# A change to a kernel

A Trainium2 kernel in raw Bass. Each change is traced through the code before it is run; then its result is given, and at the end why.

## The inputs

From the reference program:

~~~python
D_MODEL = 1024
BATCH = 1
SEQ = 256
DEPTH = 1
N_MEM = 256
EPS = 1e-6
MLSTM_HEADS = 4
MLSTM_HEAD_DIM = D_MODEL // MLSTM_HEADS
MLSTM_DIM = MLSTM_HEADS * MLSTM_HEAD_DIM
MLSTM_CHUNK = 128
CONV_WIDTH = 4
SGU_GROUPS = 8
SGU_GROUP_DIM = D_MODEL // SGU_GROUPS
SGU_DIM = SGU_GROUPS * SGU_GROUP_DIM
SGU_CHUNK = 128
N_BRANCH = 2
IN_WIDTHS = (2 * MLSTM_DIM, MLSTM_DIM, MLSTM_DIM, MLSTM_HEADS, MLSTM_HEADS, SGU_DIM, SGU_DIM, N_BRANCH * D_MODEL)
IN_DIM = sum(IN_WIDTHS)
SPLIT_POINTS = tuple(int(s) for s in np.cumsum(IN_WIDTHS)[:-1])
XATTN_HEADS = 4
XATTN_HEAD_DIM = D_MODEL // XATTN_HEADS
XATTN_DIM = XATTN_HEADS * XATTN_HEAD_DIM
MOE_GROUPS = 4
EXPERTS_PER_GROUP = 8
N_EXPERTS = MOE_GROUPS * EXPERTS_PER_GROUP
MOE_TOPK = 2
EXPERT_FF = D_MODEL // 2
MOE_BLOCK = 128
GRID_W = 64
CTX_LEN = 256
D_HYENA = 512
HYENA_ORDER = 2
FILTER_EMB = 33
FILTER_WIDTH = 64
FILTER_TARGET = 1e-2
FAST_DECAY_PCT = 0.3
SLOW_DECAY_PCT = 1.5
N_HEADS = 4
HEAD_DIM = 64
def setup_inputs(seed=0):
    out = dict(first_inputs(seed))
    for name, value in second_inputs(seed + 1).items():
        if name != "x":
            out[name + "_2"] = value
    return out
def setup_inputs(seed=0):
    import zlib
    import numpy as np
    out = dict(_drawn_inputs(seed))
    spreads = {}
    factors = {'norm_mix_g': 3.42,
     'b_gate': 8.0,
     'conv_b': 48.899,
     'mh_norm_g': 4.691,
     'sgu_norm_g': 5.064,
     'b_s': 4.104,
     'norm_x_g': 7.07,
     'norm_mem_g': 8.0,
     'b_rg': 64.0,
     'b_re': 37.744,
     'norm_f_g': 8.532,
     'b_ada_2': 3.325,
     'g_mix_post_2': 34.407,
     'g_ffn_pre_2': 2.725,
     'g_ffn_post_2': 36.074,
     'hy_conv_b_2': 28.69,
     'hy_f_b1_2': 18.183,
     'hy_f_b2_2': 19.125,
     'hy_f_b3_2': 4.639,
     'hy_f_freq_2': 25.343,
     'lambda_q1_2': 3.177,
     'lambda_k1_2': 170.824,
     'att_subln_g_2': 39.624,
     'norm_moe_g': 8.0,
     'w_rg': 3.051,
     'w_re': 3.004,
     'w1': 2.82,
     'g_mix_pre_2': 2.772,
     'hy_f_w1_2': 3.161,
     'hy_f_w2_2': 2.89,
     'hy_f_w3_2': 3.025,
     'lambda_q2_2': 8.0,
     'lambda_k2_2': 64.0}
    for name, (base, spread) in spreads.items():
        noise = np.random.default_rng([zlib.crc32(name.encode()), seed]).standard_normal(out[name].shape)
        drawn = base * np.exp(spread * noise) if base else spread * noise
        out[name] = __import__('jax').numpy.asarray(drawn.astype(out[name].dtype))
    for name, factor in factors.items():
        out[name] = (out[name] * factor).astype(out[name].dtype)
    return out
~~~

## The kernel

This version passes the check below. Parts that the changes do not touch are left out, as marked.

~~~python
from collections import deque
from contextlib import ExitStack
import concourse.bass as bass
from concourse import mybir
ALU = mybir.AluOpType
ACT = mybir.ActivationFunctionType
AX_X = mybir.AxisListType.X
F32 = mybir.dt.float32
F32R = mybir.dt.float32r
I32 = mybir.dt.int32
P = 128
D = 1024
KD = D // P
N = 256
NT = N // P
EPS = 1e-6
H = 4
DH = D // H
SG = 8
# ... lines 20 to 25 left out
DHY = 512
# ... lines 27 to 29 left out
R = 5
# ... lines 31 to 37 left out
SHEET1 = [("norm_mix_g", 8), ("norm_x_g", 8), ("norm_mem_g", 8), ("conv_w", 64),
# ... lines 39 to 43 left out
    for name, rows in sheet:
# ... lines 45 to 47 left out
S1, S1_ROWS = spans(SHEET1)
S2, S2_ROWS = spans(SHEET2)
def weight_units(w):
    def cols(a, c0, n=512):
        return a[:, c0:c0 + n].rearrange("(k p) n -> p k n", p=P)
    units = []
# ... lines 54 to 56 left out
        add(name, (lambda u, k=view.shape[1], n=view.shape[2]: u[:, 0:k * n].rearrange("p (k n) -> p k n", k=k), view))
# ... lines 58 to 81 left out
    before = len(units)
# ... lines 83 to 102 left out
def two_blocks(nc, w, out):
    units, N_BEFORE = weight_units(w)
    SLOT, AT, PARTS_UP_TO, LAST_THERE, landed = {}, [], [], [], [0] * (R + 1)
    turns = [0]
    for i, (name, parts) in enumerate(units):
        SLOT[name] = i
        if i < N_BEFORE:
            AT.append(i % R)
        elif name == "hT":
            AT.append((N_BEFORE + R - 1) % R)
# ... lines 113 to 119 stand in the diff
        def sb(name, shape, dt=F32):
            return ctx.enter_context(nc.sbuf_tensor(name, shape, dt))
        def sem(name):
            return ctx.enter_context(nc.semaphore(name))
        def both(name, shape):
            with ExitStack() as given_back:
                plain = given_back.enter_context(nc.sbuf_tensor(name, shape, F32))
            return plain, sb(f"{name}_parts", shape, F32R)
        ring, ring_parts = both("ring", [P, R + 1, 4096])
        x = sb("x", [P, NT, D])
        arena, arena_parts = both("arena", [P, 16384])
        actT, actT_parts = both("actT", [P, KD, N])
        rows = sb("rows", [P, 4, D])
        ident = sb("ident", [P, P])
        ones = sb("ones", [P, P])
        before = sb("before", [P, P])
        upto = sb("upto", [P, P])
        late = sb("late", [P, P])
        slots = sb("slots", [P, C])
        eps = sb("eps", [P, 1])
        sheet = sb("sheet", [P, P])
# ... lines 141 to 143 left out
        stat = sb("stat", [P, 64])
        msq = sb("msq", [P, 24, 2])
# ... lines 146 to 152 left out
        pick = sb("pick", [P, 2])
# ... lines 154 to 162 left out
        def tiles(o, t, n):
            return arena[:, o:o + t * n].rearrange("p (t n) -> p t n", t=t)
        qkT = tiles(0, 16, N)
        hq = arena[:, 0:2048].rearrange("p (h t n) -> p h t n", h=H, t=NT)
        wsT = tiles(2048, SG, P)
        V = tiles(4096, NT, D)
        OG = tiles(6144, NT, D)
        U = tiles(8192, NT, D)
        SV = tiles(10240, NT, D)
        G = tiles(12288, NT, 2 * D)
        COMB = tiles(12288, NT, D)
        combT = tiles(10240, KD, N)
        hat0 = tiles(12288, NT, D)
        E = work[:, 0:384]
        PR = work[:, 384:768]
        memhat = tiles(4096, NT, D)
# ... lines 179 to 209 left out
        UT = tiles(9216, NT, 3 * DHY)
# ... lines 211 to 213 left out
        Z = tiles(3072, NT, DHY)
# ... lines 215 to 224 left out
        def high_place(p):
            return ring_parts[:, p // 4, 1024 * (p % 4):1024 * (p % 4 + 1)]
# ... lines 227 to 234 stand in the diff
        hT_plain = ring[:, hT_place, KD * N:2 * KD * N].rearrange("p (k n) -> p k n", k=KD)
        zT_parts = split_tiles(0, 1024, 4)
        oT_parts = split_tiles(10240, 11264, 4)
        comb2T_parts = split_tiles(7168, 9216)
        ff_plain = tiles(12288, KD, N)
        ff_parts = split_tiles(2048, 12288)
# ... lines 241 to 260 left out
        bank_full = [sem(f"bank_full{b}") for b in range(8)]
        part_read = sem("part_read")
        high_ready, low_ready = sem("high_ready"), sem("low_ready")
        act_high, act_low = sem("act_high"), sem("act_low")
        hidden_high, hidden_low = sem("hidden_high"), sem("hidden_low")
# ... lines 266 to 271 stand in the diff
                     "comb2_ready comb_ready consts count_ready gmoe_in ctx_in decay_cols dexp dmax down filt_arg "
# ... lines 273 to 279 stand in the diff
                "sel", "gate", "gathered", "gated", "upped", "turned", "down", "scattered",
                "xg", "gt", "h13", "sil", "hid", "y0", "y1", "low0", "low1", "acc")}
            m["loaded"] = [sem(f"{tag}_loaded{r}") for r in range(R + 1)]
# ... lines 283 to 286 left out
        def moe_slot(u):
            n = ORDER.index(u)
            return R if n == R - 1 else (N_BEFORE + min(n, R - 1)) % R
# ... lines 290 to 307 left out
            def did(ins, on=None, hold=True):
                which, value = on if isinstance(on, tuple) else (chain if on is None else on, None)
                ins.then_inc(which, 1)
                if value is None:
                    value = count[id(which)] = count.get(id(which), 0) + 1
                if hold:
                    eng.wait_ge(which, value)
# ... lines 315 to 319 left out
        def full(eng, name):
            b, n = JOB[name]
            eng.wait_ge(bank_full[b], n + 1)
            return PS[b]
        def emptied(eng, *names):
            for name in names:
                b, n = JOB[name]
                eng.wait_ge(bank_free[b], n + 1)
        def jobs_of(tag, a, b=None, between="_"):
            return [f"{tag}{i}" for i in range(a)] if b is None else [f"{tag}{i}{between}{j}" for i in range(a) for j in range(b)]
        def free(name):
            return bank_free[JOB[name][0]], JOB[name][1] + 1
        @block.tensor
        def _(pe):
# ... lines 334 to 410 left out
            def split_product(name, acts, jobs, kn=KD, between=None):
                for q in range(4):
                    if between is not None:
                        between(q)
                    split_quarter(name, q, acts, jobs, kn)
            def token_jobs(tag):
# ... lines 417 to 424 stand in the diff
                    if hats is not None:
                        pe.wait_ge(s["norm_hat"], hats + t + 1)
                    for g in range(src.shape[2] // 512):
                        ps = take(names[n])
                        for j in range(4):
                            mm = pe.transpose(ps[:, j * P:(j + 1) * P], src[:, t, (4 * g + j) * P:(4 * g + j + 1) * P], ident[:])
                        give(names[n], mm)
                        n += 1
# ... lines 433 to 438 left out
            def feature_major(tag, acts, wts, kn, n_chunks):
                for c in range(0, n_chunks, 2):
                    ps = take(f"{tag}_{c // 2}")
                    for j in range(2):
                        for k in range(kn):
                            mm = pe.matmul(ps[:, j * N:(j + 1) * N], wts[:, k, (c + j) * P:(c + j + 1) * P], acts[:, k, :],
# ... lines 445 to 454 stand in the diff
                    pe.wait_ge(s["pick_ready"], 1)
                wts = unit(f"ada{j}", KD, 512)
                ps = take(f"adaA{j}")
                for k in range(KD):
                    g = k % 4
                    mm = pe.matmul(ps[32 * g:32 * g + 32, :], scT[:, k, :], wts[:, k, :], start=(k < 4), stop=(k >= 4),
                                   skip_group_check=True)
                give(f"adaA{j}", mm)
                used()
            def ada_sum(j):
                emptied(pe, f"adaA{j}")
                ps = take(f"adaB{j}")
                parts = ada_parts(j)
                if j in (4, 5, 10, 11):
                    mm = pe.matmul(ps[:], pick[:, 0:1].broadcast_to([P, P]), parts, start=True, stop=True)
                else:
# ... lines 471 to 480 stand in the diff
                    for t in range(NT):
                        for k in range(KD):
                            mm = pe.matmul(ps[:, t * 2 * H:(t + 1) * 2 * H], actT[:, k, t * P:(t + 1) * P], wif[:, k, :],
# ... lines 484 to 536 left out
            split_tokens("u0", "in8", mix_parts)
            weighted(2)
            scores(3)
            split_tokens("u1", "in9", mix_parts)
            weighted(3)
            for j in range(2):
                split_tokens(f"sv{j}", f"in{10 + j}", mix_parts)
            for j in range(4):
# ... lines 545 to 550 stand in the diff
                for j in range(4):
# ... lines 552 to 557 stand in the diff
                for i in range(2):
                    ps = take(f"mx{t}{i}")
                    for j in range(4):
# ... lines 561 to 575 stand in the diff
            turn([f"combT{i}" for i in range(4)], COMB)
            pe.wait_ge(s["filt_in"], 16 * 6)
            ps = take("f1")
            give("f1", pe.matmul(ps[0:64, 0:N], fw1, featT, start=True, stop=True))
            emptied(pe, *jobs_of("combT", 4))
            def by_tile(tag, lhs, wts, kn, t):
                for j in range(2):
                    token_major(f"{tag}{j}", lhs, wts[j], kn, (t,))
                    if t == NT - 1 and f"{tag}{j}" in SLOT:
# ... lines 585 to 664 left out
            pe.wait_ge(s["wroute_in"], 64)
# ... lines 666 to 707 left out
            def up(n, j):
# ... lines 709 to 715 left out
                mm.then_inc(moe["upped"], 1)
# ... lines 717 to 785 left out
            pe.wait_ge(act_low, 16)
# ... lines 787 to 804 left out
            def half_of_features(q):
                if q in (0, 2):
                    pe.wait_ge(act_low, 18 + q)
            for j in range(3):
                split_product(f"p{j}", hT_parts, [(f"hy{j}_{c}", [(i * N, N, None, (2 * c + i) * P) for i in range(2)]) for c in range(2)],
                              between=half_of_features if j == 0 else None)
# ... lines 811 to 917 left out
            pe.wait_ge(act_low, 22)
# ... lines 919 to 929 left out
            pe.wait_ge(act_low, 24)
# ... lines 931 to 954 left out
            for j in range(2):
                take(f"mo{j}_0")
                for q in range(4):
                    quarter_high(f"mo{j}", q)
                    if j == 0 and q in (0, 2):
                        pe.wait_ge(act_low, 25 + q // 2)
# ... lines 961 to 968 left out
            pe.wait_ge(act_low, 28)
# ... lines 970 to 980 left out
            for j in range(EARLY):
                take(f"gut{j}_0")
                for q in range(4):
                    quarter_high(f"gu{j}", q)
                    if j == 0 and q in (0, 2):
                        pe.wait_ge(act_low, 29 + q // 2)
                    first_units(0, q, j, HIGH_WEIGHTS)
            turn([f"fT{i}" for i in range(4)], hat1, hats=12, tiles_of=(1,))
            for j in range(EARLY):
# ... lines 990 to 994 left out
                for q in range(4):
                    if j == 0 and q in (0, 2):
                        pe.wait_ge(act_low, 31 + q // 2)
# ... lines 998 to 1044 left out
        def _(dve):
            did = chained(dve, dve_chain)
            inverses, lows, act_lows = [0], [0], [0]
            def split_low(count=4):
                for _ in range(count):
                    n = lows[0]
                    lows[0] += 1
                    if n < len(SPLIT):
                        src, low, high = quarter(n)
                        dve.wait_ge(high_ready, n + 1)
                        dve.tensor_tensor(low, src, high, ALU.subtract).then_inc(low_ready, 1)
            def split_activations(parts, plain=actT, which=range(4)):
                for i in which:
                    act_lows[0] += 1
                    dve.wait_ge(act_high, act_lows[0])
                    dve.tensor_tensor(eighth(i, parts[1]), eighth(i, plain), eighth(i, parts[0]), ALU.subtract).then_inc(act_low, 1)
            def split_banks(names, parts, places):
                for name, place in zip(names, places):
# ... lines 1063 to 1067 left out
                    dve.sem_inc(act_low, 1)
            def inverse_rms():
                n = inverses[0]
                inverses[0] += 1
                dve.wait_ge(s["norm_rms"], n + 1)
                did(dve.reciprocal(msq[:, n, 1:2], msq[:, n, 0:1]))
                return msq[:, n, 1:2]
            def hat(dst, src, tiles_of=range(NT), by_place=False):
                for t in tiles_of:
                    inv = inverse_rms()
                    if by_place:
                        did(dve.tensor_scalar(dst[:, t, :].rearrange("p (k q) -> p k q", k=KD),
                                              src[:, t, :].rearrange("p (q k) -> p k q", k=KD), inv, None, ALU.mult), s["norm_hat"])
                    else:
                        did(dve.tensor_scalar(dst[:, t, :], src[:, t, :], inv, None, ALU.mult), s["norm_hat"])
            def turned_by_gain(names, dst, gain, which=range(4)):
                for i in which:
                    name = names[i]
                    t, g = divmod(i, 2)
                    ps = full(dve, name)
                    did(dve.tensor_tensor(dst[:, 4 * g:4 * g + 4, t * P:(t + 1) * P], ps[:].rearrange("p (k n) -> p k n", k=4),
                                          gain[:, 4 * g:4 * g + 4].unsqueeze(2).broadcast_to([P, 4, P]), ALU.mult),
                        free(name), hold=False)
            def col1(name):
                o, n = S1[name]
                return cols1[:, o:o + n]
            def col2(name):
# ... lines 1095 to 1108 stand in the diff
                name = f"qk{j // 2}_{j % 2}"
                ps = full(dve, name)
                for sh in range(4):
                    for i in range(2):
                        c = 2 * j + i
                        src, dst = ps[:, i * N:(i + 1) * N], qkT[:, c, :]
                        if sh == 0:
                            did(dve.tensor_scalar(dst, src, cw[:, 3, c:c + 1], cb[:, c:c + 1], ALU.mult, ALU.add), hold=(i == 1))
# ... lines 1117 to 1160 left out
            def head(h):
                for t in range(NT):
# ... lines 1163 to 1169 left out
                    did(dve.tensor_scalar(den, den, stat[:, 24 + t * H + h:25 + t * H + h], None, ALU.max))
                    did(dve.reciprocal(stat[:, 57:58], den))
                    did(dve.tensor_scalar(hq[:, h, t, :], ps[:, 0:DH], stat[:, 57:58], None, ALU.mult), free(name))
# ... lines 1173 to 1175 left out
                    head(h - 1)
                split_low()
            head(H - 1)
# ... lines 1179 to 1225 stand in the diff
                if j in (4, 5, 10, 11):
                    row = rows[:, 1 if j < 6 else 2, (j % 2) * 512:(j % 2 + 1) * 512]
                    did(dve.tensor_tensor(row, ps[:], row, ALU.add), free(name))
                else:
# ... lines 1230 to 1235 stand in the diff
            def turned_modulated(names, dst, i, o, who, which=range(4)):
                for n in which:
# ... lines 1238 to 1240 left out
                    for j in range(4):
                        k = 4 * g + j
# ... lines 1243 to 1255 stand in the diff
            for i in range(4):
                if i % 2 == 0:
                    split_low()
                nm = f"xk{i // 2}_{i % 2}"
# ... lines 1260 to 1305 left out
            for h in range(H):
                ps = full(dve, f"xs{h}")
                did(dve.tensor_reduce(stat[:, 8:10], ps[:].rearrange("p (t n) -> p t n", t=2), AX_X, ALU.max))
                did(dve.tensor_scalar(stat[:, 10:12], stat[:, 8:10], -(DH ** -0.5), None, ALU.mult), s["xmax"])
                dve.wait_ge(s["xexp"], 2 * (h + 1))
# ... lines 1311 to 1370 left out
            dve.wait_ge(s["wroute_in"], 64)
# ... lines 1372 to 1483 left out
            for t in range(NT):
                inv = inverse_rms()
# ... lines 1486 to 1508 left out
            def convolve3(j):
                name = f"hy{j // 2}_{j % 2}"
                ps = full(dve, name)
                for i in range(2):
                    c = 2 * j + i
                    src, dst = ps[:, i * N:(i + 1) * N], uT[:, c, :]
# ... lines 1515 to 1546 left out
            def gated_on(o):
                for t in range(NT):
                    emptied(dve, f"utok{t}{o + 1}")
                    ps = full(dve, f"conv{o}{t}")
                    src = (Z if o else UT)[:, t, 0:DHY]
# ... lines 1552 to 1642 left out
            def post(tag, t, row, dst):
                inv = inverse_rms()
# ... lines 1645 to 1649 left out
                    did(dve.tensor_tensor(x[:, t, c], x[:, t, c], dst[:, t, c], ALU.add), s["x_new"], hold=False)
# ... lines 1651 to 1664 left out
            def first_hidden(j, t):
                name = f"gut{j}_{t}"
                dve.wait_ge(s["gut_silu"], NT * j + t + 1)
# ... lines 1668 to 1703 left out
        def _(act):
            did = chained(act, act_chain)
            norms, highs = [0], [0]
            def split_high(count=4):
                for _ in range(count):
                    n = highs[0]
                    highs[0] += 1
# ... lines 1711 to 1717 stand in the diff
                            act.wait_ge(*UNIT_END[SLOT["hT"]])
                        elif before_it is not None:
                            act.wait_ge(*PART_END[before_it])
                        act.activation(high, src, ACT.Copy).then_inc(high_ready, 1)
            def split_activations(names, parts, plain=actT, which=range(4)):
                for i in which:
                    emptied(act, names[i])
                    act.activation(eighth(i, parts[0]), eighth(i, plain), ACT.Copy).then_inc(act_high, 1)
            def split_banks(names, parts, places):
                for name, place in zip(names, places):
                    ps = full(act, name)
                    act.activation(parts[0][place], ps[:].rearrange("p (k n) -> p k n", k=4), ACT.Copy).then_inc(act_high, 1)
            def rms(src, dst, tiles_of=range(NT)):
                for t in tiles_of:
                    n = norms[0]
                    norms[0] += 1
                    did(act.activation(dst[:, t, :], src[:, t, :], ACT.Square, accum_out=msq[:, n, 0:1]))
                    did(act.activation(msq[:, n, 0:1], msq[:, n, 0:1], ACT.Sqrt, scale=1.0 / src.shape[2], bias=eps[:, 0:1]), s["norm_rms"])
            def rms_of_banks(tag, t, junk):
                n = norms[0]
                norms[0] += 1
                sums = stat[:, 2 * t:2 * t + 2]
                for half in range(2):
                    ps = full(act, f"{tag}{half}_{t}")
# ... lines 1742 to 1752 stand in the diff
                did(act.activation(scT[:, :, i], cols1[:, o:o + k], ACT.Silu), s["silu_c"])
            lrow = rows[0:H, 3, 3 * N:4 * N]
            split_high(6)
            for j in range(8):
                if j == 3:
                    ps = full(act, "iftok")
                    did(act.activation(stat[:, 8:24], ps[:, 0:16], ACT.Copy), free("iftok"))
# ... lines 1760 to 1792 left out
            split_high()
            gated(0, "u", U, ACT.Gelu_apprx_tanh)
            decay_weights(3)
            split_high()
            gated(1, "u", U, ACT.Gelu_apprx_tanh)
            split_high()
            full(act, f"s{H - 1}")
            split_activations([f"mixT{i}" for i in range(4)], gate_parts)
# ... lines 1801 to 1817 stand in the diff
                    did(act.activation(g, g, ACT.Sigmoid), s["G_ready"], hold=False)
            def ada(j):
                if j not in (0, 1, 4, 5, 7, 8):
                    full(act, f"adaB{j - 2}")
                ps = full(act, f"adaA{j}")
# ... lines 1823 to 1835 stand in the diff
                    ps = full(act, nm)
                    did(act.activation(V2[:, t, j * 512:(j + 1) * 512], ps[:], ACT.Copy), free(nm))
# ... lines 1838 to 1841 left out
            for t in range(NT):
                emptied(act, f"out0_{t}", f"out1_{t}")
                rms(x, hat2, (t,))
# ... lines 1845 to 1853 left out
            for h in range(H):
                act.wait_ge(s["xmax"], h + 1)
# ... lines 1856 to 1931 left out
            for t in range(NT):
                act.wait_ge(s["x_new"], t + 1)
# ... lines 1934 to 2033 left out
            act.wait_ge(s["x_new"], 4)
# ... lines 2035 to 2040 left out
            act.wait_ge(s["x_new"], 6)
# ... lines 2042 to 2077 left out
        def _(pool):
            did = chained(pool, pool_chain)
            pool.memset(eps[:], EPS).then_inc(s["consts"], 1)
# ... lines 2081 to 2094 left out
            pool.memset(stat[:, :], 0.0).then_inc(s["consts"], 1)
# ... lines 2096 to 2099 left out
            pool.dma_start(rows[:, 0, :], w["mh_norm_g"].broadcast_to([P, D])).then_inc(s["rows1_in"], 16)
            pool.dma_start(rows[:, 1, :], w["sgu_norm_g"].broadcast_to([P, D])).then_inc(s["rows1_in"], 16)
            emptied(pool, "sheet1")
            for name, n in SHEET2:
                o = S2[name][0]
                src = w[name]
                if name == "b_ada_2":
                    src = src[0].rearrange("(r p) -> r p", p=P)
                elif name == "b_s":
                    src = src[0]
                elif name == "hy_conv_w_2":
                    src = src[0].rearrange("w (r p) -> (w r) p", p=P)
                else:
                    src = src[0].rearrange("(r p) -> r p", p=P)
                pool.dma_start(sheet[o:o + n, :], src).then_inc(s["sheet2_in"], 16)
# ... lines 2115 to 2117 left out
            emptied(pool, "ifcols")
            for i in range(2):
# ... lines 2120 to 2125 stand in the diff
            pool.dma_start(fw2, w["hy_f_w2_2"][0]).then_inc(s["filt_in"], 16)
            for i, nm in enumerate(("hy_f_b1_2", "hy_f_b2_2", "hy_f_freq_2")):
                pool.dma_start(fcol[:, i:i + 1], w[nm][0].rearrange("(p a) -> p a", a=1)).then_inc(s["filt_in"], 16)
            pool.dma_start(gmoe[:], w["norm_moe_g"][0].rearrange("(p k) -> p k", p=P)).then_inc(s["gmoe_in"], 16)
            pool.dma_start(wroute[:, :, 0:NG], w["w_rg"][0].rearrange("(p k) n -> p k n", p=P)).then_inc(s["wroute_in"], 16)
# ... lines 2131 to 2138 stand in the diff
            pool.dma_start(rows[:, 2, :], w["b_ada_2"][:, 5 * D:6 * D].broadcast_to([P, D])).then_inc(s["rows2_in"], 16)
            pool.dma_start(rows[:, 3, :], w["g_mix_post_2"].broadcast_to([P, D])).then_inc(s["rows2_in"], 16)
            for i, nm in enumerate(("lambda_q1_2", "lambda_k1_2", "lambda_q2_2", "lambda_k2_2")):
                pool.dma_start(lam[:, i, :], w[nm].broadcast_to([P, 64])).then_inc(s["lam_in"], 16)
            pool.dma_start(subg[:], w["att_subln_g_2"].broadcast_to([P, DV])).then_inc(s["lam_in"], 16)
# ... lines 2144 to 2149 left out
            emptied(pool, *jobs_of("f3_", 2, 4, ""))
            pool.dma_start(ctxt, w["ctx_2"][0].rearrange("(t p) n -> p t n", p=P)).then_inc(s["ctx_in"], 16)
            pool.wait_ge(s["rows_g"], 1)
            pool.dma_start(rows[:, 3, :], w["hy_bias_2"].rearrange("a o n -> a (o n)").broadcast_to([P, D])).then_inc(s["rowsh_in"], 16)
            emptied(pool, *jobs_of("xout", 2, 2))
            did(pool.iota(rt[:, 704:736], [[1, NE]], base=0, channel_multiplier=0, allow_small_or_imprecise_dtypes=True), s["order_ready"])
            pool.wait_ge(s["Z_ready"], 4)
# ... lines 2157 to 2178 stand in the diff
                    j, q = divmod(u, 3)
                    nm = ("w1", "w3", "w2")[q]
                    before_unit(u)
                    src = w[nm][0, bass.ds(2 * pair + j, 1)].rearrange("a (p k) n -> p (a k) n", p=P)
                    sp.dma_start(ring[:, moe_slot(u), :].rearrange("p (k n) -> p k n", n=src.shape[2]), src)\
                      .then_inc(moe["loaded"][u], 16)
            def computed(n):
                def wait(u):
                    if u % 3 == 2:
                        sp.wait_ge(moe["down"], 2 * n + 2)
                    else:
                        sp.wait_ge(moe["upped"], 2 * n + u // 3 + 1)
                return wait
            def set_free(u):
                if moe_slot(u) == R:
                    sp.wait_ge(*PART_END[last_split])
                else:
                    sp.wait_ge(*UNIT_END[N_BEFORE + min(ORDER.index(u), R - 1) - R])
# ... lines 2197 to 2200 left out
            sp.wait_ge(s["count_ready"], 1)
            most = sp.value_load(count_i[0:1, 0:1], min_val=0, max_val=N)
            with sp.If(most > C):
# ... lines 2204 to 2206 left out
                sp.wait_ge(moe["upped"], NE * PASSES)
                sp.wait_ge(moe["down"], NE * PASSES)
# ... lines 2209 to 2214 left out
            for t in range(NT):
                for half in range(2):
                    c = slice(half * 512, (half + 1) * 512)
                    sp.wait_ge(s["x_new"], 6 + 2 * t + half + 1)
                    sp.dma_start(out[0, t * P:(t + 1) * P, c], x[:, t, c]).then_inc(s["out_stored"], 16)
            sp.wait_ge(s["out_stored"], 32 * NT)
# ... lines 2221 to 2226 left out
def shape_tables():
# ... lines 2228 to 2240 left out
    inv = (10000.0 ** (-np.arange(16, dtype=f4) / f4(16))).astype(f4)
# ... lines 2242 to 2260 left out
~~~

## The check

Each version is built for the chip and then run in the instruction-level simulator with its race detector on. The run must end, and the outputs must be finite and agree with the reference within bounds. A version can fail by a data race, a semaphore race, a deadlock, NaN or inf, wrong values, a read of memory that it has not written, or a refusal by the build. The simulator fills memory that was never written with NaN and refuses most reads of bytes that still belong to an earlier tile. The race detector takes semaphore waits and drains, with what follows from them, as order. Queue order serves between TensorE's matmuls and transposes, except in the row-tile case below; on another engine it does not order a compute instruction's write after an earlier compute instruction's read, whatever the distance. It also counts as data races, when nothing orders them, two engines on one PSUM bank and 32-partition quadrant, reads included; two matmuls from different row tiles of one tiling mode into one bank and quadrant; and two Pool instructions in which different Q7 cores both read or both write the same 16 partitions, the cores being counted from each operand's start partition. A wait on an engine's compute instruction covers its earlier compute instructions. Most reads of SBUF or PSUM bytes last written under another tensor's name are refused, padding included.

## Change 1, to the kernel above

~~~diff
--- before.py
+++ after.py
@@ -113,7 +113,7 @@
         else:
             AT.append((N_BEFORE + turns[0] % (R - 1)) % R)
             turns[0] += 1
-        landed[AT[i]] += len(parts)
+        landed[AT[i]] += len(parts) if i else 0
         PARTS_UP_TO.append(landed[AT[i]])
         LAST_THERE.append(max((j for j in range(i) if AT[j] == AT[i]), default=None))
     with ExitStack() as ctx:
@@ -227,8 +227,8 @@
         def split_tiles(high, low, k=KD):
             return [arena_parts[:, o:o + k * N].rearrange("p (k n) -> p k n", k=k) for o in (high, low)]
         mix_parts = split_tiles(14336, 12288)
-        gate_parts = split_tiles(2048, 4096)
-        mem_parts = split_tiles(14336, 8192)
+        gate_parts = [split_tiles(2048, 4096)[0], actT_parts]
+        mem_parts = [split_tiles(4096, 8192)[0], actT_parts]
         ctx_parts = [actT_parts, split_tiles(0, 10240)[1]]
         hT_place = AT[SLOT["hT"]]
         hT_parts = [ring_parts[:, hT_place, o:o + KD * N].rearrange("p (k n) -> p k n", k=KD) for o in (0, KD * N)]
@@ -266,6 +266,7 @@
         early_high, early_low = sem("early_high"), sem("early_low")
         bank_free = [sem(f"bank_free{b}") for b in range(8)]
         unit_loaded = [sem(f"unit_loaded{r}") for r in range(R + 1)]
+        first_piece = [sem(f"first_piece{q}") for q in range(4)]
         act_chain, dve_chain, pool_chain = sem("act_chain"), sem("dve_chain"), sem("pool_chain")
         s = {}
         for name in ("E_ready G_ready O_rms On_ready SVn_ready Y_ready Z_ready a_ready choice_ready "
@@ -273,7 +274,7 @@
                      "filt_in hid_ones fw3_in filt_sin gate_rows hF_ready h_rms if_ready lam_dot lam_exp lam_in mem_in "
                      "misc_in norm_hat norm_rms out_stored p_ready qk_ready order_ready pick_ready G2_ready O_ms O_clamped rope_done rope_in "
                      "route_exp route_in rows1_in rows2_in rows_g rowsh_in rowsp_in sheet1_in sheet2_in silu_c "
-                     "gut_silu upped wroute_in x_in x_new xexp xmax ").split():
+                     "gut_silu upped wroute_in x0_in x1_in x_new xexp xmax ").split():
             s[name] = sem(name)
         def moe_sems(tag):
             m = {n: sem(f"{tag}_{n}") for n in (
@@ -417,8 +418,14 @@
                 return [(f"{tag}_{t}", [(0, 512, t, 0)]) for t in range(NT)]
             def split_tokens(tag, name, acts):
                 split_product(name, acts, token_jobs(tag))
-            def split_features(tag, name, acts):
-                split_product(name, acts, [(f"{tag}_{c}", [(j * N, N, None, (2 * c + j) * P) for j in range(2)]) for c in range(2)])
+            def split_features(tag, name, acts, between=None):
+                split_product(name, acts, [(f"{tag}_{c}", [(j * N, N, None, (2 * c + j) * P) for j in range(2)]) for c in range(2)],
+                              between=between)
+            def halves_split(n):
+                def arrived(q):
+                    if q in (0, 2):
+                        pe.wait_ge(act_low, n - 2 + q)
+                return arrived
             def turn(names, src, hats=None, tiles_of=range(NT)):
                 for t in tiles_of:
                     n = 2 * t
@@ -445,10 +452,11 @@
                                            start=(k == 0), stop=(k == kn - 1))
                     give(f"{tag}_{c // 2}", mm)
             pe.wait_ge(s["consts"], 9)
+            turn([f"mixT{i}" for i in range(4)], hat0, hats=0, tiles_of=(0,))
             pe.wait_ge(s["sheet1_in"], 16 * len(SHEET1))
             ps = take("sheet1")
             give("sheet1", pe.transpose(ps[:, 0:S1_ROWS], sheet[0:S1_ROWS, :], ident[0:S1_ROWS, 0:S1_ROWS]))
-            turn([f"mixT{i}" for i in range(4)], hat0, hats=0)
+            turn([f"mixT{i}" for i in range(4)], hat0, hats=0, tiles_of=(1,))
             def ada_part(j):
                 if j == 0:
                     pe.wait_ge(s["silu_c"], 2)
@@ -471,10 +479,8 @@
                     for c in range(4):
                         mm = pe.matmul(ps[:, 2 * c:2 * c + 2], parts[:, c * P:(c + 1) * P], pick[:], start=True, stop=True)
                 give(f"adaB{j}", mm)
-            emptied(pe, *jobs_of("mixT", 4))
-            pe.wait_ge(act_low, 4)
             for j in range(4):
-                split_features(f"qk{j}", f"in{j}", mix_parts)
+                split_features(f"qk{j}", f"in{j}", mix_parts, None if j else halves_split(4))
                 if j == 1:
                     pe.wait_ge(s["misc_in"], 48)
                     ps = take("iftok")
@@ -545,6 +551,8 @@
                 if j == 0:
                     pe.wait_ge(act_low, 8)
                 split_tokens(f"g{j}", f"in{12 + j}", gate_parts)
+            turn([f"memT{i}" for i in range(4)], memhat, hats=2)
+            ada_part(0)
             ws = unit("ws", SG, P)
             for i in range(2):
                 ps = take(f"ws{i}")
@@ -552,6 +560,8 @@
                     mm = pe.transpose(ps[:, j * P:(j + 1) * P], ws[:, 4 * i + j, :], ident[:])
                 give(f"ws{i}", mm)
             used()
+            ada_part(1)
+            ada_sum(0)
             emptied(pe, "ws0", "ws1")
             pe.wait_ge(s["SVn_ready"], 2)
             for t in range(NT):
@@ -561,15 +571,13 @@
                         g = 4 * i + j
                         mm = pe.matmul(ps[:, j * P:(j + 1) * P], wsT[:, g, :], SV[:, t, g * P:(g + 1) * P], start=True, stop=True)
                     give(f"mx{t}{i}", mm)
-            ada_part(0)
-            for j in range(1, 4):
-                ada_part(j)
-                ada_sum(j - 1)
-            turn([f"memT{i}" for i in range(4)], memhat, hats=2)
+            ada_part(2)
+            ada_sum(1)
+            ada_part(3)
+            ada_sum(2)
+            split_features("xk0", "xkv0", mem_parts, halves_split(12))
             ada_sum(3)
-            pe.wait_ge(act_low, 12)
-            for j in range(2):
-                split_features(f"xk{j}", f"xkv{j}", mem_parts)
+            split_features("xk1", "xkv1", mem_parts)
             for j in range(2):
                 split_tokens(f"xv{j}", f"xkv{2 + j}", mem_parts)
             pe.wait_ge(s["comb_ready"], 1)
@@ -1095,14 +1103,20 @@
                 o, n = S2[name]
                 return cols2[:, o:o + n]
             dve.wait_ge(s["consts"], 9)
+            did(dve.tensor_reduce(pick[:], ident[:].rearrange("p (g r) -> p r g", g=4)[:, 0:2, :], AX_X, ALU.add), s["pick_ready"])
+            for t in range(NT):
+                dve.wait_ge(s[f"x{t}_in"], 16)
+                hat(hat0, x, (t,))
             full(dve, "sheet1")
             did(dve.tensor_copy(cols1[:], PS[JOB["sheet1"][0]][:, 0:S1_ROWS]), free("sheet1"))
-            dve.wait_ge(s["x_in"], 16)
-            hat(hat0, x)
-            turned_by_gain([f"mixT{i}" for i in range(4)], actT, col1("norm_mix_g"))
-            split_activations(mix_parts)
-            split_low()
-            did(dve.tensor_reduce(pick[:], ident[:].rearrange("p (g r) -> p r g", g=4)[:, 0:2, :], AX_X, ALU.add), s["pick_ready"])
+            mixT = [f"mixT{i}" for i in range(4)]
+            turned_by_gain(mixT, actT, col1("norm_mix_g"), (0, 2))
+            split_low(1)
+            split_activations(mix_parts, actT, (0, 2))
+            turned_by_gain(mixT, actT, col1("norm_mix_g"), (1, 3))
+            split_low(1)
+            split_activations(mix_parts, actT, (1, 3))
+            split_low(2)
             cw = col1("conv_w").rearrange("p (w c) -> p w c", w=4)
             cb = col1("conv_b")
             def convolve(j):
@@ -1179,47 +1193,7 @@
             split_low()
             split_activations(gate_parts)
             split_low()
-            dve.wait_ge(s["h_rms"], 1)
-            dve.wait_ge(s["rows1_in"], 32)
-            did(dve.reciprocal(stat[:, 40:48], stat[:, 32:40]))
-            emptied(dve, *jobs_of("o", 2, 2))
-            for h in range(H):
-                for t in range(NT):
-                    did(dve.scalar_tensor_tensor(out=hq[:, h, t, :], in0=hq[:, h, t, :], scalar=stat[:, 40 + h * NT + t:41 + h * NT + t],
-                                                 in1=rows[:, 0, h * DH:(h + 1) * DH], op0=ALU.mult, op1=ALU.mult))
-                    did(dve.tensor_tensor(OG[:, t, h * DH:(h + 1) * DH], OG[:, t, h * DH:(h + 1) * DH], hq[:, h, t, :], ALU.mult))
-                if h % 2:
-                    split_low(2)
-            for t in range(NT):
-                inv = inverse_rms()
-                did(dve.scalar_tensor_tensor(out=SV[:, t, :], in0=SV[:, t, :], scalar=inv, in1=rows[:, 1, :],
-                                             op0=ALU.mult, op1=ALU.mult), s["SVn_ready"], hold=False)
-            dve.wait_ge(s["rowsp_in"], 32)
-            for j in range(4):
-                if j in (0, 1):
-                    split_low()
-                for t in range(NT):
-                    ps = full(dve, f"g{j}_{t}")
-                    did(dve.tensor_tensor(G[:, t, j * 512:(j + 1) * 512], ps[:], rows[:, 2 + j // 2, (j % 2) * 512:(j % 2 + 1) * 512], ALU.add),
-                        free(f"g{j}_{t}"))
-            for i in range(2):
-                ps = full(dve, f"ws{i}")
-                did(dve.tensor_tensor(wsT[:, 4 * i:4 * i + 4, :], ps[:].rearrange("p (g n) -> p g n", g=4),
-                                      upto[:].unsqueeze(1).broadcast_to([P, 4, P]), ALU.mult), free(f"ws{i}"))
-            emptied(dve, *jobs_of("u", 2, 2))
-            bs = col2("b_s")
-            for t in range(NT):
-                for i in range(2):
-                    ps = full(dve, f"mx{t}{i}")
-                    for j in range(4):
-                        g = 4 * i + j
-                        did(dve.scalar_tensor_tensor(out=U[:, t, g * P:(g + 1) * P], in0=ps[:, j * P:(j + 1) * P], scalar=bs[:, g:g + 1],
-                                                     in1=U[:, t, g * P:(g + 1) * P], op0=ALU.add, op1=ALU.mult),
-                            free(f"mx{t}{i}") if j == 3 else None, hold=(j == 3))
-            dve.wait_ge(s["G_ready"], 8)
-            did(dve.tensor_tensor(U[:], U[:], G[:, :, D:2 * D], ALU.mult), hold=False)
-            did(dve.tensor_tensor(OG[:], OG[:], G[:, :, 0:D], ALU.mult))
-            did(dve.tensor_tensor(COMB, OG[:], U[:], ALU.add), s["comb_ready"])
+            split_low()
             def ada(j):
                 name = f"adaB{j}"
                 ps = full(dve, name)
@@ -1230,6 +1204,61 @@
                     b0, o = 4 * j, 4 * j if j < 4 else 16 + 4 * (j - 6)
                     did(dve.tensor_tensor(adaT[:, o:o + 4, :], ps[:, 0:8].rearrange("p (c n) -> p c n", n=2),
                                           col2("b_ada_2")[:, b0:b0 + 4].unsqueeze(2).broadcast_to([P, 4, 2]), ALU.add), free(name))
+            dve.wait_ge(s["h_rms"], 1)
+            dve.wait_ge(s["rows1_in"], 32)
+            did(dve.reciprocal(stat[:, 40:48], stat[:, 32:40]))
+            emptied(dve, *jobs_of("o", 2, 2))
+            for h in range(H):
+                for t in range(NT):
+                    did(dve.scalar_tensor_tensor(out=hq[:, h, t, :], in0=hq[:, h, t, :], scalar=stat[:, 40 + h * NT + t:41 + h * NT + t],
+                                                 in1=rows[:, 0, h * DH:(h + 1) * DH], op0=ALU.mult, op1=ALU.mult))
+                    did(dve.tensor_tensor(OG[:, t, h * DH:(h + 1) * DH], OG[:, t, h * DH:(h + 1) * DH], hq[:, h, t, :], ALU.mult))
+                if h % 2:
+                    split_low(2)
+            for t in range(NT):
+                inv = inverse_rms()
+                did(dve.scalar_tensor_tensor(out=SV[:, t, :], in0=SV[:, t, :], scalar=inv, in1=rows[:, 1, :],
+                                             op0=ALU.mult, op1=ALU.mult), s["SVn_ready"], hold=False)
+            split_low(2)
+            hat(memhat, memhat)
+            dve.wait_ge(s["rowsp_in"], 32)
+            for j in range(4):
+                if j == 0:
+                    split_low(2)
+                for t in range(NT):
+                    ps = full(dve, f"g{j}_{t}")
+                    did(dve.tensor_tensor(G[:, t, j * 512:(j + 1) * 512], ps[:], rows[:, 2 + j // 2, (j % 2) * 512:(j % 2 + 1) * 512], ALU.add),
+                        free(f"g{j}_{t}"))
+                if j == 2:
+                    dve.wait_ge(s["G_ready"], 4)
+                    did(dve.tensor_tensor(OG[:], OG[:], G[:, :, 0:D], ALU.mult), hold=False)
+            memT = [f"memT{i}" for i in range(4)]
+            turned_by_gain(memT, actT, col1("norm_mem_g"), (0, 2, 1, 3))
+            for i in range(2):
+                ps = full(dve, f"ws{i}")
+                did(dve.tensor_tensor(wsT[:, 4 * i:4 * i + 4, :], ps[:].rearrange("p (g n) -> p g n", g=4),
+                                      upto[:].unsqueeze(1).broadcast_to([P, 4, P]), ALU.mult), free(f"ws{i}"))
+            split_activations(mem_parts, actT, (0, 2))
+            emptied(dve, *jobs_of("u", 2, 2))
+            bs = col2("b_s")
+            for t in range(NT):
+                for i in range(2):
+                    ps = full(dve, f"mx{t}{i}")
+                    for j in range(4):
+                        g = 4 * i + j
+                        did(dve.scalar_tensor_tensor(out=U[:, t, g * P:(g + 1) * P], in0=ps[:, j * P:(j + 1) * P], scalar=bs[:, g:g + 1],
+                                                     in1=U[:, t, g * P:(g + 1) * P], op0=ALU.add, op1=ALU.mult),
+                            free(f"mx{t}{i}") if j == 3 else None, hold=(j == 3))
+            dve.wait_ge(s["G_ready"], 8)
+            ada(0)
+            ada(1)
+            split_low(1)
+            split_activations(mem_parts, actT, (1, 3))
+            split_low(3)
+            ada(2)
+            did(dve.tensor_tensor(U[:], U[:], G[:, :, D:2 * D], ALU.mult))
+            did(dve.tensor_tensor(COMB, OG[:], U[:], ALU.add), s["comb_ready"])
+            ada(3)
             def modulated_gain(i, gname, o, who):
                 did(dve.scalar_tensor_tensor(out=gsc[:, i, :], in0=adaT[:, o + 8:o + 16, who], scalar=1.0, in1=col2(gname),
                                              op0=ALU.add, op1=ALU.mult))
@@ -1243,13 +1272,6 @@
                         did(dve.tensor_scalar(dst[:, k, t * P:(t + 1) * P], ps[:, j * P:(j + 1) * P], gsc[:, i, k:k + 1],
                                               adaT[:, o + k, who:who + 1], ALU.mult, ALU.add),
                             free(name) if j == 3 else None, hold=False)
-            hat(memhat, memhat)
-            for j in range(3):
-                ada(j)
-            turned_by_gain([f"memT{i}" for i in range(4)], actT, col1("norm_mem_g"))
-            split_activations(mem_parts)
-            split_low()
-            ada(3)
             modulated_gain(0, "g_mix_pre_2", 0, 0)
             modulated_gain(1, "g_mix_pre_2", 0, 1)
             split_low()
@@ -1711,7 +1733,9 @@
                     if n < len(SPLIT):
                         src, low, high = quarter(n)
                         name, q, place, before_it = SPLIT[n]
-                        if q == 0:
+                        if SLOT[name] == 0:
+                            act.wait_ge(first_piece[q], 16)
+                        elif q == 0:
                             i = SLOT[name]
                             act.wait_ge(unit_loaded[AT[i]], 16 * PARTS_UP_TO[i])
                         if before_it == "hT":
@@ -1742,11 +1766,25 @@
                     did(act.activation(junk[:, t, half * 512:(half + 1) * 512], ps[:], ACT.Square, accum_out=sums[:, half:half + 1]))
                 did(act.activation(msq[:, n, 0:1], sums[:, 0:1], ACT.Identity, bias=sums[:, 1:2]))
                 did(act.activation(msq[:, n, 0:1], msq[:, n, 0:1], ACT.Sqrt, scale=1.0 / D, bias=eps[:, 0:1]), s["norm_rms"])
+            for name, n in SHEET1:
+                o = S1[name][0]
+                src = w[name] if name == "c_ctx_2" else w[name][0]
+                if name == "conv_w":
+                    src = src.rearrange("w (r p) -> (w r) p", p=P)
+                else:
+                    src = src.rearrange("(r p) -> r p", p=P)
+                act.dma_start(sheet[o:o + n, :], src).then_inc(s["sheet1_in"], 16)
             act.wait_ge(s["consts"], 9)
-            act.wait_ge(s["x_in"], 16)
-            rms(x, hat0)
-            split_activations([f"mixT{i}" for i in range(4)], mix_parts)
-            split_high()
+            did(act.activation(msq[:, 23, 0:1], eps[:, 0:1], ACT.Sqrt))
+            for t in range(NT):
+                act.wait_ge(s[f"x{t}_in"], 16)
+                rms(x, hat0, (t,))
+            mixT = [f"mixT{i}" for i in range(4)]
+            split_high(1)
+            split_activations(mixT, mix_parts, actT, (0, 2))
+            split_high(1)
+            split_activations(mixT, mix_parts, actT, (1, 3))
+            split_high(2)
             emptied(act, "sheet1")
             for i, nm in enumerate(("c_2", "c_ctx_2")):
                 o, k = S1[nm]
@@ -1801,17 +1839,21 @@
             gated(0, "sv", SV, ACT.Gelu_apprx_tanh)
             split_high()
             gated(1, "sv", SV, ACT.Gelu_apprx_tanh)
+            split_high(2)
             emptied(act, *[f"num{h}{t}" for h in range(H) for t in range(NT)])
             for h in range(H):
                 for t in range(NT):
                     did(act.activation(G[:, 0, 0:DH], hq[:, h, t, :], ACT.Square, accum_out=stat[:, 32 + h * NT + t:33 + h * NT + t]))
+            split_high(2)
             did(act.activation(stat[:, 32:40], stat[:, 32:40], ACT.Sqrt, scale=1.0 / DH, bias=eps[:, 0:1]), s["h_rms"])
-            split_high(2)
+            split_high(1)
             rms(SV, tiles(12288, NT, D))
-            split_high(2)
+            split_high(1)
+            act.wait_ge(s["mem_in"], 16)
+            rms(memhat, tiles(12288, NT, D))
             for j in range(4):
                 if j in (0, 1):
-                    split_high()
+                    split_high(4 - 2 * j)
                 for t in range(NT):
                     emptied(act, f"g{j}_{t}")
                     g = G[:, t, j * 512:(j + 1) * 512]
@@ -1823,13 +1865,13 @@
                 did(act.activation(ada_parts(j), ps[:], ACT.Copy), free(f"adaA{j}"), hold=False)
             ada(0)
             ada(1)
-            act.wait_ge(s["mem_in"], 16)
-            rms(memhat, tiles(0, NT, D))
+            memT = [f"memT{i}" for i in range(4)]
+            full(act, "memT3")
+            split_activations(memT, mem_parts, actT, (0, 2, 1, 3))
             ada(2)
+            split_high(2)
             ada(3)
-            split_high()
-            split_activations([f"memT{i}" for i in range(4)], mem_parts)
-            split_high(12)
+            split_high(2 + 12)
             for j in range(2):
                 for t in range(NT):
                     nm = f"xv{j}_{t}"
@@ -2120,6 +2162,7 @@
                 pool.dma_start(rows[:, 2 + i, :], w["b_gate"][:, i * D:(i + 1) * D].broadcast_to([P, D])).then_inc(s["rowsp_in"], 16)
             for t in range(NT):
                 full(pool, f"num{H - 1}{t}")
+            pool.dma_start(memhat, w["mem"][0].rearrange("(t p) n -> p t n", p=P)).then_inc(s["mem_in"], 16)
             did(pool.memset(work[64:65, 384:640], 1.0), s["hid_ones"])
             pool.dma_start(featT, w["feat"]).then_inc(s["filt_in"], 16)
             pool.dma_start(fw1, w["hy_f_w1_2"][0]).then_inc(s["filt_in"], 16)
@@ -2131,8 +2174,6 @@
             pool.dma_start(wroute[:, :, NG:], w["w_re"][0].rearrange("(p k) n -> p k n", p=P)).then_inc(s["wroute_in"], 16)
             pool.dma_start(rbias[:, 0:NG], w["b_rg"].broadcast_to([P, NG])).then_inc(s["wroute_in"], 16)
             pool.dma_start(rbias[:, NG:], w["b_re"].broadcast_to([P, NE])).then_inc(s["wroute_in"], 16)
-            full(pool, "g3_1")
-            pool.dma_start(memhat, w["mem"][0].rearrange("(t p) n -> p t n", p=P)).then_inc(s["mem_in"], 16)
             pool.wait_ge(s["comb_ready"], 1)
             pool.dma_start(rows[:, 0, :], w["norm_f_g"].rearrange("(a n) -> a n", a=1).broadcast_to([P, D])).then_inc(s["rows2_in"], 16)
             pool.dma_start(rows[:, 1, :], w["b_ada_2"][:, 2 * D:3 * D].broadcast_to([P, D])).then_inc(s["rows2_in"], 16)
@@ -2157,22 +2198,19 @@
             pool.dma_start(rows[:, 3, :], w["g_ffn_post_2"].broadcast_to([P, D])).then_inc(s["rowsh_in"], 16)
         @block.sync
         def _(sp):
-            sp.dma_start(x[:], w["x"][0].rearrange("(t p) n -> p t n", p=P)).then_inc(s["x_in"], 16)
-            for name, n in SHEET1:
-                o = S1[name][0]
-                src = w[name] if name == "c_ctx_2" else w[name][0]
-                if name == "conv_w":
-                    src = src.rearrange("w (r p) -> (w r) p", p=P)
-                else:
-                    src = src.rearrange("(r p) -> r p", p=P)
-                sp.dma_start(sheet[o:o + n, :], src).then_inc(s["sheet1_in"], 16)
+            for t in range(NT):
+                sp.dma_start(x[:, t, :], w["x"][0, t * P:(t + 1) * P, :]).then_inc(s[f"x{t}_in"], 16)
+            for q in range(4):
+                k = KD // 4
+                sp.dma_start(ring[:, AT[0], 1024 * q:1024 * (q + 1)].rearrange("p (k n) -> p k n", k=k),
+                             units[0][1][0][1][:, k * q:k * (q + 1), :]).then_inc(first_piece[q], 16)
             def load(i):
                 last = LAST_THERE[i]
                 if last is not None and (i < N_BEFORE or last >= N_BEFORE):
                     sp.wait_ge(*UNIT_END[last])
                 for place, view in units[i][1]:
                     sp.dma_start(place(ring[:, AT[i], :]), view).then_inc(unit_loaded[AT[i]], 16)
-            for i in range(N_BEFORE):
+            for i in range(1, N_BEFORE):
                 load(i)
             def pair_loads(pair, before_unit):
                 for u in ORDER:
~~~

### Trace

**Step 1. The hunks, in order.**
- `landed` skips unit 0. `gate_parts` and `mem_parts` now put their low part in `actT_parts`, and mem high goes to arena 4096.
- New semaphores are `first_piece[0..3]`; `x_in` becomes `x0_in` and `x1_in`.
- PE: `halves_split`, mixT by tile around `sheet1`, memT and ada parts moved among ws, mx and xk.
- DVE: pieces in order 0,2,1,3; `split_low` counts moved; memhat hat, memT and ada moved earlier; OG gated at j == 2.
- ACT: sheet1 DMAs, a Sqrt into `msq[:, 23]`, moved `split_high` counts, `rms(memhat)` with scratch at 12288.
- Pool: memhat load after num3. SP: x per tile, unit 0 in four pieces.

**Step 2. Unit 0 and x.** `ring[:, AT[0], 1024*q:...]` takes k = 2q, 2q+1 of 512 columns, and ACT waits `first_piece[q] >= 16` for quarter q. Unit 0 adds 0 to `landed`, so the next unit in its slot waits 16 times its own parts on `unit_loaded`, and SP starts at `range(1, N_BEFORE)`. Each semaphore has one DMA in flight, so a full 16 means all landed, as the Trainium skill's DMA page states. x0 and x1 are each waited by ACT and DVE before use.

**Step 3. mix pieces over hat0.** Is mix low (12288..14336) written while PE still transposes hat0 (same bytes)? Pieces 0 and 2 are k 0..3, that is 12288..13312, which is hat0 tile 0. DVE has passed `full(mixT2)`, which follows mixT0 and mixT1 on PE. Pieces 1 and 3 cover tile 1 and come after `full(mixT3)`. PE's q0 waits `act_low` 2 and q2 waits 4; DVE increments in the order 0,2,1,3, after ACT's `act_high` in that order. The turn of tile 1 keeps n = 2t.

**Step 4. sheet1 and msq.** PE waits `sheet1_in` at 16*len(SHEET1), and ACT may issue DMAs. DVE does both hats before `full("sheet1")`, while PE needs hat 0 before `sheet1`: no cycle. `msq[:, 23]` is written after `consts` 9 and `did` holds.

**Step 5. gate low in actT.** `tensor_tensor(eighth(i, actT_parts), eighth(i, actT), high, subtract)` overwrites exactly the bytes it reads, after `act_high` shows ACT has read them. The iftok matmuls read plain actT; ACT passes `full("iftok")` before the gate split, so `act_high` carries that order. PE then reads the low part under `actT_parts`, the name that wrote it. memT's rewrite of actT comes after DVE's `full` on every g job through g3_1.

**Step 6. memhat and mem high at 4096.** Are V's readers done when memhat lands? Pool waits `full` on num30 and num31, the last weighted products. Gate low no longer sits there. `hat(memhat, memhat)` waits norm_rms 5 and 6: x gives 1 and 2, SV 3 and 4, memhat 5 and 6 on both engines. mem high overwrites memhat after ACT's `full("memT3")`, which covers all four transposes, so the write after read holds. The xk and V2 destinations are left out, so whether they meet 4096..6144 while xk1 and xv read it is not printed.

**Step 7. Scratch at 12288.** rms(memhat) writes 12288..14336, where G tile 0 goes. DVE's first write of G follows its wait for norm_rms 6, and so both scratch writes. `sv` products, the last readers of mix low there, were read by ACT before.

**Step 8. Split totals.** From the last gated sv to the end of the 12 following mem, ACT did 2+2+8+4+12 = 28 before and does 2+2+1+1+4+2+2+14 = 28 now. DVE, from after the gate split to ada(3), did 4+8+4 = 16 and does 4+4+2+2+1+3 = 16.

**Step 9. Can DVE's `split_low(2)` at j == 0 starve?** DVE has done 4+4+2 more than its count D before it, so it needs D+12 highs. ACT gives A+10 before `emptied(act, "g0_0")` and two more after it, and DVE empties g0 only after these lows. With A = D the two would wait on each other for ever. The visible `split_high(6)` after the first four puts ACT at 10, two ahead of a multiple of four. With A = D+2, A+10 = D+12 and the wait is met before g0. The hidden loops decide A, but the two-ahead reading also explains the added `split_low()` before `h_rms`: ACT's second new pair would need lows that DVE formerly made after `h_rms`. The suspicion weakens without closing entirely.

**Step 10. Banks in that stretch.** Assuming four high places, the last highs before g0 is emptied need g2's four quarters run, so g0, g1 and g2 hold six outputs at once. Eight banks can hold them; the `JOB` map is left out.

**Step 11. ada, memT, ws, xk.** PE: memT, adaA0, ws, adaA1, adaB0, mx, adaA2, adaB1, adaA3, adaB2, xk0, adaB3. ACT does ada 0 and 1, waits memT3, splits mem, then ada(2), which needs adaB0 and adaA2; PE gives both without any later ACT step. DVE: memT, ws, low pieces 0 and 2, mx, ada 0 and 1, then lows; adaB1 needs only adaA1 emptied. xk0 waits `act_low` 10 then 12, and counts 4, 8, 12 agree. DVE's `ada(3)` follows all the lows of xk0. No cycle shows. ada0 is now used before the ws unit, and memT before ws; `UNIT_END`, `used` and same-bank orders are left out, so no finding rests there.

**Step 12. G, OG, COMB.** At j == 2 DVE waits `G_ready` 4, which is j = 0 and 1 for both tiles, exactly `G[:, :, 0:D]`. The OG product has `hold=False`, but later held instructions cover it before COMB overwrites G. `G_ready` 8 precedes the U product.

**Step 13. Weighing.** No printed line yields a certain fault. The riskiest new access is the in-place low part in actT, closed by `dve.wait_ge(act_high, act_lows[0])` and by `full(dve, f"g{j}_{t}")` before memT. The remaining risk is a hang from the hidden split lead or bank and unit order, with a race at 4096 or a ring slot second. The forecast is a pass.

Verdict before the run: it passes the check (chance of passing: 62 in 100).

### Result

The version deadlocked.

~~~text
DeadlockException: Deadlock detected!
simulate(): machine quiescent with 20 timeline(s) still parked — deadlock:
  core 0 I-1268: parked on SemWait { wait: SyncWait { sync_type: semaphore, id: 109, ant_name: Some("high_ready"), wait_mode: sem_ge_imm, wait_value: Some(63), wait_reg: None }, receive_overhead_ns: 12 }
  core 0 I-6189: parked on SemWait { wait: SyncWait { sync_type: semaphore, id: 109, ant_name: Some("high_ready"), wait_mode: sem_ge_imm, wait_value: Some(63), wait_reg: None }, receive_overhead_ns: 7 }
  core 0 I-8275: parked on SemWait { wait: SyncWait { sync_type: semaphore, id: 118, ant_name: Some("bank_free1"), wait_mode: sem_ge_imm, wait_value: Some(7), wait_reg: None }, receive_overhead_ns: 8 }
[cut]
~~~

## Trying a fix

Step 9's `split_low(2)` at j == 0: `high_ready` 63 is its D+11, so D is 52. ACT's `split_high(2)` at j == 1 would supply it; `bank_free1` 7 is likely its earlier g0 wait (message cut). The lows must follow g0's emptying, leaving ACT's spacing intact.

~~~diff
--- before.py
+++ after.py
@@ -1224,5 +1224,5 @@
             dve.wait_ge(s["rowsp_in"], 32)
             for j in range(4):
-                if j == 0:
+                if j == 1:
                     split_low(2)
                 for t in range(NT):
~~~

DVE now frees g0_0 and g0_1 before asking for highs 63 and 64, which ACT makes at j == 1 right after those same waits. DVE's total stays 68 through xk0, so no later count moves. g1 to g3 need no extra bank, as the products before high 63 are already issued. The stretch behind the stop, with memT, ada and xk, has not run yet; its hidden unit and bank order could still hang or race. Chance of passing: 77 in 100.

The patched version passed the check.

The pass confirms that asking for the two lows after g0 is freed cures the hang; the patched version was not run on a chip. It adds no wait and gives up only the early place of two lows. The engine names behind the waits, and so D = 52, are inferred, and "g1 to g3 need no extra bank" rests on left-out lines.

## Why change 1 failed

The rule comes from the code's own semaphore waits: no wait may stand before an increment for which its own setter must wait before it sets. Before the change, ACT made four highs at j = 0 and four at j = 1, and DVE took four lows in each pass, so g0 was freed before the later highs were needed. These are ordinary waits in the program, so a chip would hang too (not run).

The trace in hindsight. Step 9 found the exact cycle and its condition ("With A = D the two would wait on each other for ever"), then set it aside for A = D+2. That lead was read from `split_high(6)` alone, without DVE's count for the same stretch, and a motive for the added `split_low()` was offered as support.

The printed edits paired otherwise. ACT's 2+2 before `h_rms` meets DVE's added 4, ACT's 1+1+4 meets DVE's 2+2+2, and the last two stand at j = 1 on ACT but at j = 0 on DVE. This did not prove A = D, but it made the hang the likelier reading. The run, with the engines as inferred, stopped ACT after high 62, which is A+10, so A was 52 like D and step 9's D+2 was false.

Step 11's "No cycle shows" did not take up this ring again. Step 8 mislabels its DVE span: counted from directly after `split_activations(gate_parts)` it is 20 before and 20 after, because the existing `split_low()` was omitted on both sides. Step 13 named "the hidden split lead" as a risk of a hang, yet still put a pass first.

To carry over. When split work is moved between two engines' loops, pair each low with its high in order, and check that no low waited on before a bank is freed needs a high that its engine issues only after waiting for that bank. A lead for one engine needs both engines' counts.
